# Moving the upper part of the expert token gather from the scalar engine to the vector engine, with the scalar expert loop made a hardware loop

A Trainium2 kernel in raw Bass, reviewed for correctness before it was run.

## The reference

~~~python
import math
import jax, jax.numpy as jnp
from jax import lax
import numpy as np
D_MODEL = 1024
BATCH = 1
SEQ = 128
DEPTH = 2
DEC_BATCH = 1
DEC_SEQ = 512
PAST_LEN = 128
GRID_W = 64
D_CONV = 512
CONV_WIDTH = 31
N_HEADS = 4
HEAD_DIM = 64
V_DIM = 2 * HEAD_DIM
D_QK = N_HEADS * 2 * HEAD_DIM
D_ATTN = N_HEADS * V_DIM
D_MIX = D_CONV + D_ATTN
D_IN = 2 * D_CONV + 2 * D_QK + D_ATTN
N_EXPERTS = 16
EC_FACTOR = 2
D_EXPERT = 1024
ROPE_BASE = 10000.0
ROPE_AXIS = HEAD_DIM // 2
EPS = 1e-6
Q_BLOCK = 128
kernel_name = "hymba_conformer_diffattn_ec_dit_step"
def rms_norm(x, g):
    x32 = x.astype(jnp.float32)
    y = x32 * lax.rsqrt(jnp.mean(x32 * x32, axis=-1, keepdims=True) + EPS)
    return y.astype(x.dtype) * g
def modulation(cvec, w_mod, b_mod):
    m = jax.nn.silu(cvec) @ w_mod + b_mod
    return jnp.split(m, 6, axis=-1)
def axial_rope_tables(T):
    rows = T // GRID_W
    row = jnp.repeat(jnp.arange(rows, dtype=jnp.float32), GRID_W)
    col = jnp.tile(jnp.arange(GRID_W, dtype=jnp.float32), rows)
    inv = ROPE_BASE ** (-jnp.arange(0, ROPE_AXIS, 2, dtype=jnp.float32) / ROPE_AXIS)
    ar = row[:, None] * inv
    ac = col[:, None] * inv
    shp = (1, T, 1, 1, ROPE_AXIS // 2)
    return (jnp.cos(ar).reshape(shp), jnp.sin(ar).reshape(shp),
            jnp.cos(ac).reshape(shp), jnp.sin(ac).reshape(shp))
def rotate_half_pairs(x, cos, sin):
    n = x.shape[-1] // 2
    x1, x2 = x[..., :n], x[..., n:]
    cos = cos.astype(x.dtype)
    sin = sin.astype(x.dtype)
    return jnp.concatenate([x1 * cos - x2 * sin, x2 * cos + x1 * sin], axis=-1)
def apply_axial_rope(x, rope):
    cos_r, sin_r, cos_c, sin_c = rope
    return jnp.concatenate([rotate_half_pairs(x[..., :ROPE_AXIS], cos_r, sin_r),
                            rotate_half_pairs(x[..., ROPE_AXIS:], cos_c, sin_c)], axis=-1)
def diff_attention(q, k, v, lam):
    B, S = q.shape[0], q.shape[1]
    nb = S // Q_BLOCK
    qb = q.reshape(B, nb, Q_BLOCK, N_HEADS, 2, HEAD_DIM).transpose(1, 0, 2, 3, 4, 5)
    scale = HEAD_DIM ** -0.5
    def one_block(qi):
        s = jnp.einsum('bqhcd,bkhcd->bchqk', qi, k).astype(jnp.float32) * scale
        p = jax.nn.softmax(s, axis=-1)
        a = p[:, 0] - lam * p[:, 1]
        return jnp.einsum('bhqk,bkhv->bqhv', a.astype(v.dtype), v)
    o = lax.map(one_block, qb)
    return o.transpose(1, 0, 2, 3, 4).reshape(B, S, N_HEADS, V_DIM)
def conv_module(a, g, conv_w, conv_b, ln_g, ln_b):
    u = a * jax.nn.sigmoid(g)
    u = lax.conv_general_dilated(
        u, conv_w[:, None, :].astype(u.dtype), window_strides=(1,),
        padding=[(CONV_WIDTH // 2, CONV_WIDTH // 2)],
        dimension_numbers=('NWC', 'WIO', 'NWC'), feature_group_count=D_CONV) + conv_b
    u32 = u.astype(jnp.float32)
    mu = jnp.mean(u32, axis=-1, keepdims=True)
    var = jnp.mean((u32 - mu) ** 2, axis=-1, keepdims=True)
    un = ((u32 - mu) * lax.rsqrt(var + EPS)).astype(u.dtype) * ln_g + ln_b
    return jax.nn.silu(un)
def expert_choice(h, w_router, w_gate, w_up, w_down):
    B, T, D = h.shape
    C = EC_FACTOR * T // N_EXPERTS
    aff = jax.nn.softmax(jnp.einsum('btd,de->bte', h, w_router).astype(jnp.float32), axis=-1)
    gsel, idx = lax.top_k(aff.transpose(0, 2, 1), C)
    xs = jax.vmap(lambda hb, ib: hb[ib])(h, idx)
    hid = jax.nn.silu(jnp.einsum('becd,edf->becf', xs, w_gate)) * jnp.einsum('becd,edf->becf', xs, w_up)
    ye = jnp.einsum('becf,efd->becd', hid, w_down) * gsel[..., None].astype(h.dtype)
    return jax.vmap(lambda yb, ib: jnp.zeros((T, D), yb.dtype).at[ib.reshape(-1)].add(yb.reshape(-1, D)))(ye, idx)
def trunk_layer(x, cvec, layer_idx, rope, ctx_k, ctx_v, norm1_g, w_mod, b_mod, w_in, conv_w, conv_b,
                conv_ln_g, conv_ln_b, lambda_q1, lambda_k1, lambda_q2, lambda_k2, subln_g, w_out,
                norm2_g, w_router, w_gate, w_up, w_down):
    B, T, _ = x.shape
    sh1, sc1, g1, sh2, sc2, g2 = modulation(cvec, w_mod, b_mod)
    h = rms_norm(x, norm1_g) * (1 + sc1) + sh1
    z = h @ w_in
    conv_a, conv_g, q, k, v = jnp.split(
        z, [D_CONV, 2 * D_CONV, 2 * D_CONV + D_QK, 2 * D_CONV + 2 * D_QK], axis=-1)
    q = q.reshape(B, T, N_HEADS, 2, HEAD_DIM)
    k = k.reshape(B, T, N_HEADS, 2, HEAD_DIM)
    v = v.reshape(B, T, N_HEADS, V_DIM)
    if rope is None:
        keys, vals = k, v
    else:
        q = apply_axial_rope(q, rope)
        keys = jnp.concatenate([apply_axial_rope(k, rope), ctx_k.astype(k.dtype)], axis=1)
        vals = jnp.concatenate([v, ctx_v.astype(v.dtype)], axis=1)
    lam_init = 0.8 - 0.6 * math.exp(-0.3 * layer_idx)
    lam = (jnp.exp(jnp.sum(lambda_q1.astype(jnp.float32) * lambda_k1.astype(jnp.float32)))
           - jnp.exp(jnp.sum(lambda_q2.astype(jnp.float32) * lambda_k2.astype(jnp.float32))) + lam_init)
    o = diff_attention(q, keys, vals, lam)
    o = rms_norm(o, subln_g) * (1.0 - lam_init)
    mix = jnp.concatenate([conv_module(conv_a, conv_g, conv_w, conv_b, conv_ln_g, conv_ln_b),
                           o.reshape(B, T, D_ATTN)], axis=-1)
    x = x + g1 * (mix @ w_out)
    h2 = rms_norm(x, norm2_g) * (1 + sc2) + sh2
    x = x + g2 * expert_choice(h2, w_router, w_gate, w_up, w_down)
    return x, k, v
def setup_inputs(seed: int = 0) -> dict:
    key = jax.random.key(seed)
    ks = jax.random.split(key, 32)
    def nrm(k, shape, scale):
        return jax.random.normal(k, shape, jnp.float32) * scale
    gain = lambda k, shape: 1.0 + nrm(k, shape, 0.01)
    return {
        "x_prompt": nrm(ks[0], (BATCH, SEQ, D_MODEL), 1.0),
        "x_sample": nrm(ks[1], (DEC_BATCH, DEC_SEQ, D_MODEL), 1.0),
        "c": nrm(ks[2], (DEC_BATCH, D_MODEL), 1.0),
        "cache_k": nrm(ks[3], (DEC_BATCH, DEPTH, PAST_LEN, N_HEADS, 2, HEAD_DIM), 1.0),
        "cache_v": nrm(ks[4], (DEC_BATCH, DEPTH, PAST_LEN, N_HEADS, V_DIM), 1.0),
        "c_ctx": nrm(ks[5], (D_MODEL,), 1.0),
        "norm1_g": gain(ks[6], (DEPTH, D_MODEL)),
        "w_mod": nrm(ks[7], (DEPTH, D_MODEL, 6 * D_MODEL), 0.5 * D_MODEL ** -0.5),
        "b_mod": nrm(ks[8], (DEPTH, 6 * D_MODEL), 0.02),
        "w_in": nrm(ks[9], (DEPTH, D_MODEL, D_IN), D_MODEL ** -0.5),
        "conv_w": nrm(ks[10], (DEPTH, CONV_WIDTH, D_CONV), CONV_WIDTH ** -0.5),
        "conv_b": nrm(ks[11], (DEPTH, D_CONV), 0.02),
        "conv_ln_g": gain(ks[12], (DEPTH, D_CONV)),
        "conv_ln_b": nrm(ks[13], (DEPTH, D_CONV), 0.02),
        "lambda_q1": nrm(ks[14], (DEPTH, HEAD_DIM), 0.1),
        "lambda_k1": nrm(ks[15], (DEPTH, HEAD_DIM), 0.1),
        "lambda_q2": nrm(ks[16], (DEPTH, HEAD_DIM), 0.1),
        "lambda_k2": nrm(ks[17], (DEPTH, HEAD_DIM), 0.1),
        "subln_g": gain(ks[18], (DEPTH, V_DIM)),
        "w_out": nrm(ks[19], (DEPTH, D_MIX, D_MODEL), D_MIX ** -0.5),
        "norm2_g": gain(ks[20], (DEPTH, D_MODEL)),
        "w_router": nrm(ks[21], (DEPTH, D_MODEL, N_EXPERTS), D_MODEL ** -0.5),
        "w_gate": nrm(ks[22], (DEPTH, N_EXPERTS, D_MODEL, D_EXPERT), D_MODEL ** -0.5),
        "w_up": nrm(ks[23], (DEPTH, N_EXPERTS, D_MODEL, D_EXPERT), D_MODEL ** -0.5),
        "w_down": nrm(ks[24], (DEPTH, N_EXPERTS, D_EXPERT, D_MODEL), D_EXPERT ** -0.5),
        "final_norm_g": gain(ks[25], (D_MODEL,)),
    }
def reference(x_prompt, x_sample, c, cache_k, cache_v, c_ctx, norm1_g, w_mod, b_mod, w_in, conv_w,
              conv_b, conv_ln_g, conv_ln_b, lambda_q1, lambda_k1, lambda_q2, lambda_k2, subln_g,
              w_out, norm2_g, w_router, w_gate, w_up, w_down, final_norm_g):
    rope = axial_rope_tables(x_sample.shape[1])
    c_ctx_vec = c_ctx[None, None, :]
    c_lat = c[:, None, :]
    xp, xs = x_prompt, x_sample
    new_k, new_v = [], []
    for l in range(DEPTH):
        w = (norm1_g[l], w_mod[l], b_mod[l], w_in[l], conv_w[l], conv_b[l], conv_ln_g[l], conv_ln_b[l],
             lambda_q1[l], lambda_k1[l], lambda_q2[l], lambda_k2[l], subln_g[l], w_out[l], norm2_g[l],
             w_router[l], w_gate[l], w_up[l], w_down[l])
        xp, kp, vp = trunk_layer(xp, c_ctx_vec, l, None, None, None, *w)
        new_k.append(kp)
        new_v.append(vp)
        xs, _, _ = trunk_layer(xs, c_lat, l, rope, cache_k[:, l], cache_v[:, l], *w)
    y_prompt = rms_norm(xp, final_norm_g)
    y_sample = rms_norm(xs, final_norm_g)
    new_cache_k = jnp.stack(new_k, axis=1)
    new_cache_v = jnp.stack(new_v, axis=1)
    return (y_prompt, y_sample, new_cache_k, new_cache_v)
_drawn_inputs = setup_inputs
def setup_inputs(seed=0):
    import zlib
    import numpy as np
    out = dict(_drawn_inputs(seed))
    spreads = {}
    factors = {'norm1_g': 5.74,
     'conv_b': 6.766,
     'conv_ln_g': 8.0,
     'conv_ln_b': 8.0,
     'lambda_k2': 2.717,
     'subln_g': 8.0,
     'norm2_g': 6.4,
     'final_norm_g': 5.554}
    for name, (base, spread) in spreads.items():
        noise = np.random.default_rng([zlib.crc32(name.encode()), seed]).standard_normal(out[name].shape)
        drawn = base * np.exp(spread * noise) if base else spread * noise
        out[name] = __import__('jax').numpy.asarray(drawn.astype(out[name].dtype))
    for name, factor in factors.items():
        out[name] = (out[name] * factor).astype(out[name].dtype)
    return out
~~~

## The kernel before

This version passed the check below.

Parts that the change does not touch are left out, as marked.

~~~python
import math
from contextlib import ExitStack
import numpy as np
import concourse.bass as bass
from concourse import mybir
D = 1024
DEPTH = 2
N_CTX, N_LAT, PAST = 128, 512, 128
N_TOK = N_CTX + N_LAT
H, HD = 4, 64
VD = 2 * HD
D_CONV, TAPS = 512, 31
GRID_W = 64
ROPE_BASE, ROPE_AXIS = 10000.0, HD // 2
EXPERTS, D_EXP = 16, 1024
CAP_CTX, CAP_LAT = 2 * N_CTX // EXPERTS, 2 * N_LAT // EXPERTS
CAP = CAP_LAT + CAP_CTX
EPS = 1e-6
P = 128
KD = D // P
TILES = N_TOK // P
CH = D_CONV // P
HALO = TAPS // 2
U_LEN = HALO + N_CTX + HALO + N_LAT + HALO
C_LEN = N_CTX + HALO + N_LAT
LAT0 = N_CTX + HALO
BANK = 512
UNIT = KD * BANK
SLOTS = 6
MAP_STEP = BANK + 3 * P
MOD_ORDER = (0, 1, 2, 3, 4, 5, 10, 11, 6, 7, 8, 9)
MOD_FIRST = 4
BLK = BANK // P
HALF = P // 2
STRIP = P // 4
PROJ_ORDER = (0, 1, 3, 2, 4)
BLOCKS = 4 * BLK + TILES
BLOCK_LIST = ((0, 0), (1, 0), (0, 1), (1, 1), (0, 2), (0, 3), (1, 2), (1, 3)) + tuple(
    (i, b) for i in (2, 3) for b in range(BLK))
PROJ_SLOTS = ((0, 1), (2, 3))
MOD_SLOTS = ((2, 3), (1, 0))
UNIT_SLOTS = ((2, 3, 4, 5, 1, 0), (1, 0, 4, 5, 3, 2))
OUT_SLOTS = ((1, 0), (3, 2))
MOD_LIST = ([(0, m) for m in MOD_ORDER] + [(1, m) for m in MOD_ORDER[:MOD_FIRST]],
            [(1, m) for m in MOD_ORDER[MOD_FIRST:]])
MOD_EARLY = (MOD_FIRST, 0)
MOD_BLOCK = 8
MOD_GROUP = 4
MOD_COLS = 2 * MOD_GROUP
ATT = TILES * H
OUT_TILES = (1, 2, 3, 4, 0)
TOP_ROUNDS = CAP // 8
PICK_SPLIT = 40
PICK_LOAD = 8
# ... lines 55 to 60 left out
def build(nc, x_prompt, x_sample, c, cache_k, cache_v, c_ctx, norm1_g, w_mod, b_mod, w_in, conv_w, conv_b,
# ... lines 62 to 65 left out
    ALU, ACT = mybir.AluOpType, mybir.ActivationFunctionType
    AX = mybir.AxisListType.X
    lam_init = [0.8 - 0.6 * math.exp(-0.3 * l) for l in range(DEPTH)]
    ctx = ExitStack()
    with ctx:
        def sb(name, shape, dt=f32):
            return ctx.enter_context(nc.sbuf_tensor(name, shape, dt))
        def signal(name, per_layer=0, unit=1):
            return Signal(ctx.enter_context(nc.semaphore(name)), per_layer, unit)
        x_res = nc.dram_tensor("x_res", (N_TOK, D), f32, kind="Internal").ap()
        picks = nc.dram_tensor("picks", (EXPERTS, CAP), u32, kind="Internal").ap()
# ... lines 77 to 157 left out
        ps = ctx.enter_context(nc.psum_tensor("ps", [P, 8, BANK], f32))
# ... lines 159 to 268 left out
        def tokens(t):
            return slice(t * P, (t + 1) * P)
        def picks_of(engine, e, at, n):
            src = top_i[0:1, at:at + n] if e == 0 else pick_row[:, e * CAP + at:e * CAP + at + n]
            return nc.values_load_multi_w_load_instructions(
                src, engines=[engine], min_val=0, max_val=(N_LAT if at < CAP_LAT else N_CTX) - 1,
                skip_runtime_bounds_check_because="max_index counts within the row that it searched")[1]
        def picked_row(j, pick):
            rows = mix[:, :, N_CTX:N_TOK] if j < CAP_LAT else mix[:, :, 0:N_CTX]
            return rows[:, :, bass.ds(pick, 1)]
# ... lines 279 to 294 left out
        def _(sp):
# ... lines 296 to 317 left out
            for l in range(DEPTH):
# ... lines 319 to 351 left out
                for i in range(6):
# ... lines 353 to 362 left out
                    expert_unit(l, 0, i)
                sp.wait_ge(*top_round.at(l, TOP_ROUNDS))
                sp.dma_start(picks, top_i).then_inc(picks_stored.sem, 16)
                sp.wait_ge(*picks_stored.at(l, 1))
                sp.dma_start(pick_row, picks.rearrange("(a e) n -> a (e n)", a=1)).then_inc(picks_loaded.sem, 16)
                with sp.Fori(1, EXPERTS) as e:
                    for i in range(6):
# ... lines 370 to 377 left out
        def _(pe):
# ... lines 379 to 432 left out
            for l in range(DEPTH):
# ... lines 434 to 658 left out
                def gate_up(e, b):
                    pe.wait_ge(*picked_lo_ready.at(l, e + 1))
                    pe.wait_ge(*picked_hi_ready.at(l, e + 1))
                    for i in range(4):
                        pe.wait_ge(*expert_loaded[i].at(l, e + 1))
                        w = ring[:, UNIT_SLOTS[l][i], :].rearrange("p (k n) -> p k n", k=KD // 2)
                        for f in range(KD):
                            for kk in range(KD // 2):
                                k = (i // 2) * (KD // 2) + kk
                                for c in range(2):
                                    o = f * P + c * HALF
                                    last = nc.tensor.matmul(
                                        ps[c * HALF:(c + 1) * HALF, 2 * (i % 2) + f // BLK,
                                           f % BLK * CAP:(f % BLK + 1) * CAP],
                                        w[:, kk, o:o + HALF], picked_t[:, b, k, :],
                                        start=(k == 0 and f % BLK == 0), stop=(k == KD - 1 and f % BLK == BLK - 1))
                        last.then_inc(expert_used.sem, 1)
                def down(e):
                    for half in range(2):
# ... lines 678 to 680 left out
                        for d in range(KD):
                            for kk in range(KD // 2):
                                k = half * (KD // 2) + kk
                                for c in range(2):
                                    o = d * P + c * HALF
                                    last = nc.tensor.matmul(
                                        ps[c * HALF:(c + 1) * HALF, 4 + d // BLK, d % BLK * CAP:(d % BLK + 1) * CAP],
                                        w[:, kk, o:o + HALF], hid[:, k, :],
                                        start=(k == 0 and d % BLK == 0), stop=(k == KD - 1 and d % BLK == BLK - 1))
                            if half == 1 and d == BLK - 1:
                                last.then_inc(result_lo_done.sem, 1)
                        last.then_inc(expert_used.sem, 1)
                def result_transposes(e):
# ... lines 694 to 697 left out
                    last.then_inc(result_back.sem, 1)
                with nc.Fori(0, EXPERTS // 2, engines=[mybir.EngineType.PE], hint_back_edge=True) as pair:
                    for b in range(2):
                        gate_up(2 * pair + b, b)
# ... lines 702 to 705 left out
        def _(act):
# ... lines 707 to 717 left out
            def copy_mod_rows(l, group):
                act.wait_ge(*mod_rows_done.at(l, (group + 1) * MOD_GROUP))
                if l + group > 0:
                    act.wait_ge(*mod_cols_done.at(l, group))
                nc.scalar.activation(mod_rows, ps[:, 6, :], ACT.Copy).then_inc(mod_rows_copied.sem, 1)
            def block_mod_rows(l, n):
                u = mod_at(l, n)
                if u is not None and u % MOD_GROUP == MOD_GROUP - 1:
                    copy_mod_rows(l, u // MOD_GROUP)
            for l in range(DEPTH):
# ... lines 728 to 742 left out
                if MOD_EARLY[l]:
                    for t in range(TILES):
                        square_tile(t)
                    for t in range(TILES):
                        act.wait_ge(*x_transposed.at(l, t + 1))
                        nc.scalar.activation(mix[:, 4:KD, tokens(t)],
                                             ps[:, 2 * (t % 3) + 1, :].rearrange("p (k n) -> p k n", k=4), ACT.Copy)\
                          .then_inc(h_hi_ready.sem, 1)
                    copy_mod_rows(l, 0)
# ... lines 752 to 758 left out
                else:
                    for t in range(3):
                        square_tile(t)
                    for t in range(TILES):
                        h_hi(t)
                        if t + 3 < TILES:
                            square_tile(t + 3)
                for n, (i, b) in enumerate(BLOCK_LIST):
                    lat, con = ps[:, 2 * (n % 3), :], ps[:, 2 * (n % 3) + 1, 0:N_CTX]
                    act.wait_ge(*proj_done.at(l, n + 1))
                    if i == 0:
                        if b == 0:
                            act.wait_ge(*halo_zero.at(l, 1))
                        nc.scalar.activation(u[:, b, HALO + LAT0:HALO + LAT0 + N_LAT], lat, ACT.Copy)
                        last = nc.scalar.activation(u[:, b, HALO:HALO + N_CTX], con, ACT.Copy)
                    elif i == 1:
                        if b >= 2:
                            act.wait_ge(*glu_ready.at(l, b - 1))
                        nc.scalar.activation(conv_tmp[:, b % 2, LAT0:C_LEN], lat, ACT.Sigmoid)
                        last = nc.scalar.activation(conv_tmp[:, b % 2, 0:N_CTX], con, ACT.Sigmoid)
                    else:
                        dst, scale = (k_t, 1.0) if i == 2 else (q_t, HD ** -0.5)
                        nc.scalar.activation(dst[:, b, N_CTX:N_TOK], lat, ACT.Copy, scale=scale)
                        last = nc.scalar.activation(dst[:, b, 0:N_CTX], con, ACT.Copy, scale=scale)
                    last.then_inc(proj_copied.sem, 1)
                    block_mod_rows(l, n)
# ... lines 785 to 799 left out
                for t in range(TILES):
                    n = 4 * BLK + t
                    act.wait_ge(*proj_done.at(l, n + 1))
                    nc.scalar.activation(v_tok[:, t, :], ps[:, 2 * (n % 3), :], ACT.Copy).then_inc(proj_copied.sem, 1)
                    block_mod_rows(l, n)
                    if t == 2 and l == 0:
                        act.wait_ge(*lam_summed.at(0, 1))
                        nc.scalar.activation(lam_e[:], lam_e[:], ACT.Exp).then_inc(lam_exped.sem, 1)
# ... lines 808 to 812 left out
                act.wait_ge(*glu_ready.at(l, CH))
                nc.scalar.activation(key_rows, ps[:, 6, :], ACT.Copy).then_inc(keys_copied.sem, 1)
                def store_cache():
                    act.wait_ge(*proj_copied.at(l, 4 * BLK + 1))
# ... lines 817 to 837 left out
                def mix_o(t):
                    act.wait_ge(*o_transposed.at(l, t + 1))
                    nc.scalar.activation(mix[:, CH:KD, tokens(t)], ps[:, 6, :].rearrange("p (h n) -> p h n", h=H),
                                         ACT.Copy, scale=sub_cols[:, l:l + 1]).then_inc(o_mixed.sem, 1)
                exps(0)
                exps(1)
                store_cache()
                for s in range(ATT):
                    n = N_TOK if s >= H else N_CTX
                    if s > H and s % H == 3:
                        mix_o(s // H - 1)
                    act.wait_ge(*a_transposed.at(l, s + 1))
                    if s > 0:
                        act.wait_ge(*pv_done.at(l, s))
                    nc.scalar.activation(a_col[:, 0:n], ps[:, 6:8, :].rearrange("p b n -> p (b n)")[:, 0:n], ACT.Copy)\
                      .then_inc(a_col_ready.sem, 1)
                    if s + 2 < ATT:
                        exps(s + 2)
                conv_out()
                act.wait_ge(*gates_transposed.at(l, 1))
                for v in range(2):
                    for n in range(2):
                        last = nc.scalar.activation(gate1[:, v, n * BANK:(n + 1) * BANK], ps[:, 2 + 2 * v + n, :],
                                                    ACT.Copy)
                last.then_inc(gates_ready.sem, 1)
                mix_o(TILES - 1)
                act.wait_ge(*gates_transposed.at(l, 2))
                for n in range(2):
                    last = nc.scalar.activation(gate2[:, n * BANK:(n + 1) * BANK], ps[0:CAP, 4 + n, :], ACT.Copy)
                last.then_inc(gates_ready.sem, 1)
                def unit_rows(i):
                    act.wait_ge(*x2_ready.at(l, i + 1))
                    if i > 0:
                        act.wait_ge(*x2_transposed.at(l, i))
                    nc.scalar.activation(x_norm[:], x_tile[:, i % 2, :], ACT.Square,
                                         accum_out=ssq[:, TILES:TILES + 1]).then_inc(ssq2_ready.sem, 1)
                    act.wait_ge(*rstd2_ready.at(l, i + 1))
                    nc.scalar.activation(x_norm[:], x_tile[:, i % 2, :], ACT.Copy, scale=rstd[:, TILES:TILES + 1])\
                      .then_inc(unit_row_ready.sem, 1)
                def h2_hi(i):
                    v = vec(OUT_TILES[i])
                    act.wait_ge(*x2_transposed.at(l, i + 1))
                    for k in range(4, KD):
                        last = nc.scalar.activation(mix[:, k, tokens(OUT_TILES[i])], ps[:, 5, tokens(k - 4)], ACT.Identity,
                                                    scale=scale2[:, k, v:v + 1], bias=mod[:, l, 3 * KD + k, v:v + 1])
                    last.then_inc(h2_hi_ready.sem, 1)
                def router_exp(i):
                    act.wait_ge(*r_max_ready.at(l, i + 1))
                    nc.scalar.activation(r_exp[:], ps[:, 6, 0:EXPERTS], ACT.Exp, bias=r_max[:],
                                         accum_out=r_sum[:]).then_inc(r_exp_ready.sem, 1)
                unit_rows(0)
                h2_hi(0)
                for i in range(1, TILES - 1):
                    unit_rows(i)
                    router_exp(i - 1)
                    h2_hi(i)
                router_exp(TILES - 2)
                unit_rows(TILES - 1)
                h2_hi(TILES - 1)
                router_exp(TILES - 1)
                def pick_hi(e):
                    for at in range(PICK_SPLIT, CAP, PICK_LOAD):
                        if e == 0:
                            act.wait_ge(*top_round.at(l, at // 8 + 1))
                        elif e == 1 and at == PICK_SPLIT:
                            act.wait_ge(*picks_loaded.at(l, 1))
                        for j, pick in enumerate(picks_of(mybir.EngineType.Activation, e, at, PICK_LOAD), at):
                            last = nc.scalar.activation(picked_t[:, e % 2, :, j:j + 1], picked_row(j, pick), ACT.Copy)
                    last.then_inc(picked_hi_ready.sem, 1)
                pick_hi(0)
                for e in range(EXPERTS):
                    if e + 1 < EXPERTS:
                        pick_hi(e + 1)
                    for half in range(2):
                        act.wait_ge(*expert_used.at(l, e * 6 + 3))
                        nc.scalar.activation(silu_g[:, half, :].rearrange("p (f n) -> p f n", f=BLK),
                                             halves(half), ACT.Silu)\
                          .then_inc(silu_ready.sem, 1)
                    for half in range(2):
                        if half == 0:
                            act.wait_ge(*result_lo_done.at(l, e + 1))
                        else:
                            act.wait_ge(*expert_used.at(l, e * 6 + 6))
                        nc.scalar.activation(result_t[:, half * BLK:(half + 1) * BLK, :], halves(4 + half), ACT.Copy)\
                          .then_inc(result_copied.sem, 1)
            for t in range(TILES):
                act.wait_ge(*tile_loaded[t].at(DEPTH, 1))
                if t > 0:
                    act.wait_ge(*ssq_ready.at(DEPTH, t))
                nc.scalar.activation(x_tile[:, 1, :], x_all[:, t, :], ACT.Square, accum_out=ssq[:, t:t + 1])\
                  .then_inc(ssq_ready.sem, 1)
            act.wait_ge(*cache_stored.at(DEPTH - 1, 2))
        @block.vector
        def _(dve):
            steps = [0]
            def step(ins):
                ins.then_inc(dve_step.sem, 1)
                steps[0] += 1
                return steps[0]
            def own(n):
                dve.wait_ge(dve_step.sem, n)
            def setup_columns():
                dve.wait_ge(*consts_ready.at(0, 2))
                nc.vector.tensor_reduce(pair_sum[:], ident[:].rearrange("p (c n) -> p n c", c=4)[:, 0:MOD_COLS, :], AX, ALU.add)
                dve.wait_ge(*setup_transposed.at(0, 2))
                nc.vector.tensor_copy(conv_cols[:].rearrange("p l n -> p (l n)"), ps[:, 7, 0:DEPTH * TAPS * CH])
                nc.vector.tensor_copy(par_cols[:].rearrange("p l n -> p (l n)"),
                                      ps[:, 7, DEPTH * TAPS * CH:DEPTH * (TAPS * CH + C_ALL)])\
                  .then_inc(par_ready.sem, 1)
                dve.wait_ge(*par_ready.at(0, 1))
            def setup_lambda():
                dve.wait_ge(*misc_loaded.at(0, 4 * DEPTH + 3 * DEPTH + 2))
                own(step(nc.vector.tensor_tensor(lam_prod, lam_rows[:, :, 0:4:2, :], lam_rows[:, :, 1:4:2, :], ALU.mult)))
                nc.vector.tensor_reduce(lam_e[:], lam_prod, AX, ALU.add).then_inc(lam_summed.sem, 1)
            def setup_past():
                dve.wait_ge(*past_transposed.at(0, 1))
                for layer in range(DEPTH):
                    last = nc.vector.tensor_copy(past_k_t[:, layer].rearrange("p h n -> p (h n)"),
                                                 ps[:, 1 + 4 * layer, :])
                last.then_inc(past_copied.sem, 1)
            def setup_constants():
                dve.wait_ge(*lam_exped.at(0, 1))
                for l in range(DEPTH):
                    nc.vector.tensor_scalar(neg_lam[:, l:l + 1], lam_e[:, l, 1:2], lam_e[:, l, 0:1], -lam_init[l],
                                            ALU.subtract, ALU.add)
                    last = nc.vector.tensor_scalar(sub_cols[:, l:l + 1], par_cols[:, l, C_SUB:C_SUB + 1],
                                                   1.0 - lam_init[l], None, ALU.mult)
                last.then_inc(setup_copied.sem, 1)
            setup_columns()
            for l in range(DEPTH):
# ... lines 968 to 976 left out
                def gain(dst, layer, q, at):
                    g = par_cols[:, layer, at:at + KD].unsqueeze(2).to_broadcast([P, KD, 2])
                    return nc.vector.scalar_tensor_tensor(dst, mod[:, layer, q * KD:(q + 1) * KD, :], 1.0, g,
                                                          ALU.add, ALU.mult)
                def tile_mean_square(t):
                    dve.wait_ge(*ssq_ready.at(l, t + 1))
                    nc.vector.tensor_scalar(mean_sq[:, t:t + 1], ssq[:, t:t + 1], 1.0 / D, EPS,
                                            ALU.mult, ALU.add).then_inc(mean_sq_ready.sem, 1)
                def normalise(t):
                    dve.wait_ge(*rstd_ready.at(l, t + 1))
                    nc.vector.tensor_scalar(x_all[:, t, :], x_all[:, t, :], rstd[:, t:t + 1], None, ALU.mult)\
                      .then_inc(x_norm_ready.sem, 1)
                def h_lo(t):
                    dve.wait_ge(*x_transposed.at(l, t + 1))
                    v = vec(t)
                    for k in range(4):
                        last = nc.vector.tensor_scalar(mix[:, k, tokens(t)], ps[:, 2 * (t % 3), tokens(k)],
                                                       scale1[:, l, k, v:v + 1], mod[:, l, k, v:v + 1],
                                                       ALU.mult, ALU.add)
                    last.then_inc(h_lo_ready.sem, 1)
                if l > 0:
                    dve.wait_ge(*mod1_ready.at(l, 1))
                tile_mean_square(0)
                for t in range(TILES):
                    if t + 1 < TILES:
                        tile_mean_square(t + 1)
                    normalise(t)
                    if l > 0 and t > 0:
                        h_lo(t - 1)
                if l == 0:
# ... lines 1007 to 1016 left out
                    for k in range(4):
                        for v, cols in ((0, slice(0, N_CTX)), (1, slice(N_CTX, N_TOK))):
                            nc.vector.tensor_scalar(mix[:, k, cols], mix[:, k, cols], scale1[:, l, k, v:v + 1],
                                                    mod[:, l, k, v:v + 1], ALU.mult, ALU.add)\
                              .then_inc(k_lo_ready.sem, 1)
                else:
                    h_lo(TILES - 1)
                def glu(b):
                    dve.wait_ge(*proj_copied.at(l, block_no(1, b) + 1))
                    for ucol, col, n in ((HALO, 0, N_CTX), (HALO + LAT0, LAT0, N_LAT)):
                        dst = u[:, b, ucol:ucol + n]
                        last = nc.vector.tensor_tensor(dst, dst, conv_tmp[:, b % 2, col:col + n], ALU.mult)
                    last.then_inc(glu_ready.sem, 1)
                done = [0] * CH
                def taps(chunks, t0, t1):
                    for t in range(t0, t1):
                        for j in chunks:
                            w = conv_cols[:, l, t * CH + j:t * CH + j + 1]
                            src = u[:, j, t:t + C_LEN]
                            if t == 0:
                                dve.wait_ge(*glu_ready.at(l, j + 1))
                                ins = nc.vector.tensor_scalar(acc[:, j, :], src, w,
                                                              par_cols[:, l, C_CB + j:C_CB + j + 1],
                                                              ALU.mult, ALU.add)
                            else:
                                own(done[j])
                                ins = nc.vector.scalar_tensor_tensor(acc[:, j, :], src, w, acc[:, j, :],
                                                                     ALU.mult, ALU.add)
                            if t == TAPS - 1:
                                ins.then_inc(conv_ready.sem, 1)
                            else:
                                done[j] = step(ins)
                def rotate(i):
# ... lines 1050 to 1053 left out
                    own(step(last))
                    nc.vector.tensor_tensor(x, x, cos_sb[:].unsqueeze(1).to_broadcast([P, H, N_LAT]), ALU.mult)
                    own(step(nc.vector.tensor_tensor(rope_tmp, rope_tmp,
                                                     sin_sb[:].unsqueeze(1).to_broadcast([P, H, N_LAT]), ALU.mult)))
                    nc.vector.tensor_tensor(x, x, rope_tmp, ALU.add).then_inc(rope_ready.sem, 1)
                glu(0)
# ... lines 1060 to 1073 left out
                for j in range(CH):
                    for c0, c1, bank in ((LAT0, C_LEN, 1), (0, N_CTX, 3)):
                        last = nc.vector.scalar_tensor_tensor(acc[:, j, c0:c1], ps[:, bank, 0:c1 - c0], -1.0 / D_CONV,
                                                              acc[:, j, c0:c1], ALU.mult, ALU.add)
                    last.then_inc(centred.sem, 1)
                if l == 0:
# ... lines 1080 to 1084 left out
                for j in range(CH):
                    for c0, c1 in ((0, N_CTX), (LAT0, C_LEN)):
                        last = nc.vector.tensor_tensor(acc[:, j, c0:c1], acc[:, j, c0:c1], conv_rstd[:, c0:c1], ALU.mult)
                    last.then_inc(conv_normed.sem, 1)
                first, units = MOD_EARLY[l], len(MOD_LIST[l])
# ... lines 1090 to 1107 left out
                def o_norm(t):
                    b = t % 2
                    own(step(nc.vector.tensor_tensor(o_sq[:], o_tok[:, b], o_tok[:, b], ALU.mult)))
                    own(step(nc.vector.tensor_reduce(o_ss[:, b, :], o_sq[:], AX, ALU.add)))
                    nc.vector.tensor_scalar(o_ss[:, b, :], o_ss[:, b, :], 1.0 / VD, EPS, ALU.mult, ALU.add)\
                      .then_inc(o_mean_sq_ready.sem, 1)
                def o_scale(t):
                    b = t % 2
                    dve.wait_ge(*o_rstd_ready.at(l, t + 1))
                    nc.vector.tensor_tensor(o_tok[:, b], o_tok[:, b],
                                            o_rstd[:, b, :].unsqueeze(2).to_broadcast([P, H, VD]), ALU.mult)\
                      .then_inc(o_normed.sem, 1)
                def take_o(s):
                    dve.wait_ge(*pv_done.at(l, s + 1))
                    nc.vector.tensor_scalar(o_tok[:, (s // H) % 2, s % H, :], ps[:, 7, tokens(1)],
                                            row_r[:, s % 3, 0:1], None, ALU.mult)\
                      .then_inc(o_copied.sem, 1)
                    if s % H == H - 1:
# ... lines 1126 to 1129 left out
                for s in range(ATT):
# ... lines 1131 to 1134 left out
                    own(step(nc.vector.scalar_tensor_tensor(row_c[:, b:b + 1], row_sum[:, b, 0:1], neg_lam[:, l:l + 1],
                                                            row_r[:, s % 3, 1:2], ALU.mult, ALU.mult)))
                    nc.vector.scalar_tensor_tensor(a_row[:, b, 0:n], prob[:, b, 1, 0:n], row_c[:, b:b + 1],
                                                   prob[:, b, 0, 0:n], ALU.mult, ALU.add)\
                      .then_inc(a_ready.sem, 1)
                    if s + 2 < ATT:
                        row_max(s + 2)
                    if s > 0:
                        take_o(s - 1)
                    if s > H and s % H == 1:
                        o_scale(s // H - 1)
                    if s == H:
# ... lines 1147 to 1150 left out
                def x2(i):
# ... lines 1152 to 1155 left out
                    y = ps[:, 2 * b:2 * b + 2, :].rearrange("p b n -> p (b n)")
                    own(step(nc.vector.tensor_tensor(out_tmp, y, gate1[:, vec(OUT_TILES[i]), :], ALU.mult)))
                    dve.wait_ge(*x_loaded[b].at(l, i // 2 + 1))
                    nc.vector.tensor_tensor(x_tile[:, b, :], x_tile[:, b, :], out_tmp, ALU.add)\
                      .then_inc(x2_ready.sem, 1)
                def mean_square(i):
                    dve.wait_ge(*ssq2_ready.at(l, i + 1))
                    nc.vector.tensor_scalar(mean_sq[:, TILES:TILES + 1], ssq[:, TILES:TILES + 1], 1.0 / D, EPS,
                                            ALU.mult, ALU.add).then_inc(mean_sq2_ready.sem, 1)
                def h2_lo(i):
                    dve.wait_ge(*x2_transposed.at(l, i + 1))
                    v = vec(OUT_TILES[i])
                    for k in range(4):
                        last = nc.vector.tensor_scalar(mix[:, k, tokens(OUT_TILES[i])], ps[:, 4, tokens(k)], scale2[:, k, v:v + 1],
                                                       mod[:, l, 3 * KD + k, v:v + 1], ALU.mult, ALU.add)
                    last.then_inc(h2_lo_ready.sem, 1)
                def router_max(i):
# ... lines 1173 to 1175 left out
                def affinity(i):
                    dve.wait_ge(*r_exp_ready.at(l, i + 1))
                    own(step(nc.vector.reciprocal(r_sum[:], r_sum[:])))
                    nc.vector.tensor_scalar(aff[:], r_exp[:], r_sum[:], None, ALU.mult).then_inc(aff_ready.sem, 1)
                def take_aff(i):
                    dve.wait_ge(*aff_transposed.at(l, i + 1))
# ... lines 1182 to 1184 left out
                def top_rounds(cols, at, rounds, n):
                    left = aff_t[:, cols]
                    for r in rounds:
                        i = at + 8 * r
                        own(step(nc.vector.max(top_v[:, i:i + 8], left)))
                        nc.vector.max_index(top_i[:, i:i + 8], top_v[:, i:i + 8], left).then_inc(top_round.sem, 1)
                        if r + 1 == n:
                            dve.wait_ge(*top_round.at(l, i // 8 + 1))
                        else:
                            own(step(nc.vector.match_replace(left, top_v[:, i:i + 8], left, -1.0)))
# ... lines 1195 to 1197 left out
                x2(0)
                mean_square(0)
                x2(1)
                for i in range(last):
                    h2_lo(i)
                    if i + 1 < last:
                        mean_square(i + 1)
                    if i + 2 < last:
                        x2(i + 2)
                    if i > 0:
                        take_aff(i - 1)
                    router_max(i)
                    affinity(i)
                take_aff(last - 1)
                top_latent(0, 1)
                x2(last)
                top_latent(1, 2)
                mean_square(last)
                top_latent(2, 3)
                h2_lo(last)
                top_latent(3, 5)
                router_max(last)
                top_latent(5, 6)
                affinity(last)
                top_latent(6, CAP_LAT // 8)
                take_aff(last)
                top_rounds(slice(0, N_CTX), CAP_LAT, range(CAP_CTX // 8), CAP_CTX // 8)
                own(step(nc.vector.tensor_copy(top_f, top_i)))
                nc.vector.tensor_scalar_add(top_f[:, 0:CAP_LAT], top_f[:, 0:CAP_LAT], float(N_CTX))\
                  .then_inc(top_ready.sem, 1)
                dve.wait_ge(*top_transposed.at(l, 1))
                nc.vector.tensor_copy(row_idx[:], ps[0:CAP, 4, 0:EXPERTS])
                nc.vector.tensor_copy(gsel[:], ps[0:CAP, 5, 0:EXPERTS]).then_inc(result_taken.sem, 1)
                dve.wait_ge(*result_taken.at(l, 1))
                def gated_hidden(e):
                    for half in range(2):
                        dve.wait_ge(*expert_used.at(l, e * 6 + 4))
                        dve.wait_ge(*silu_ready.at(l, e * 2 + half + 1))
                        nc.vector.tensor_tensor(hid[:, half * BLK:(half + 1) * BLK, :],
                                                silu_g[:, half, :].rearrange("p (f n) -> p f n", f=BLK),
                                                halves(2 + half), ALU.mult).then_inc(hid_ready.sem, 1)
                def gated_result(e):
                    dve.wait_ge(*result_back.at(l, e + 1))
                    dve.wait_ge(*residual_written[0].at(l, e + 3))
                    nc.vector.scalar_tensor_tensor(added, ps[0:CAP, 6:8, :].rearrange("p b n -> p (b n)"),
                                                   gsel[:, bass.ds(e, 1)], gate2[:], ALU.mult, ALU.mult)\
                      .then_inc(result_taken.sem, 1)
                with dve.Fori(0, EXPERTS) as e:
                    gated_hidden(e)
                    gated_result(e)
            def last_mean_square(t):
                dve.wait_ge(*ssq_ready.at(DEPTH, t + 1))
                nc.vector.tensor_scalar(mean_sq[:, t:t + 1], ssq[:, t:t + 1], 1.0 / D, EPS, ALU.mult, ALU.add)\
                  .then_inc(mean_sq_ready.sem, 1)
            dve.wait_ge(*gain_loaded.at(0, 1))
            last_mean_square(0)
            for t in range(TILES):
                if t + 1 < TILES:
                    last_mean_square(t + 1)
                dve.wait_ge(*rstd_ready.at(DEPTH, t + 1))
                nc.vector.scalar_tensor_tensor(x_all[:, t, :], x_all[:, t, :], rstd[:, t:t + 1], x_norm[:],
                                               ALU.mult, ALU.mult).then_inc(y_ready.sem, 1)
        @block.gpsimd
        def _(pool):
            steps = [0]
            def step(ins):
                ins.then_inc(pool_step.sem, 1)
                steps[0] += 1
                return steps[0]
            def own(n):
                pool.wait_ge(pool_step.sem, n)
            def inv_sqrt(dst, src, ready):
                nc.gpsimd.tensor_tensor(dst, src, neg_half[:, 0:src.shape[1]], ALU.pow).then_inc(ready.sem, 1)
            nc.gpsimd.memset(eps[:], EPS)
            nc.gpsimd.memset(neg_half[:], -0.5)
            own(step(nc.gpsimd.memset(ident[:], 0.0)))
            nc.gpsimd.affine_select(out=ident[:], in_=ident[:], compare_op=ALU.not_equal, fill=1.0, base=0,
                                    pattern=[[-1, P]], channel_multiplier=1).then_inc(consts_ready.sem, 1)
            nc.gpsimd.memset(cond_silu[:], 0.0)
            nc.gpsimd.memset(ones[:], 1.0).then_inc(consts_ready.sem, 1)
            def load_x(dst, l, t, loaded):
                src = input_rows(t) if l == 0 else x_res[tokens(t), :]
                pool.dma_start(dst, src).then_inc(loaded.sem, 16)
            def load_misc():
                for l in range(DEPTH):
                    for f, src in enumerate((lambda_q1, lambda_k1, lambda_q2, lambda_k2)):
                        pool.dma_start(lam_rows[:, l, f, :], src[l:l + 1, :].to_broadcast([P, HD]))\
                            .then_inc(misc_loaded.sem, 16)
                    pool.dma_start(past_k[:, l, :], cache_k[0, l].rearrange("t h c d -> t (h c d)"))\
                        .then_inc(misc_loaded.sem, 16)
                    pool.dma_start(past_v[:, l, :], cache_v[0, l].rearrange("t h d -> t (h d)"))\
                        .then_inc(misc_loaded.sem, 16)
                    pool.dma_start(router[:, l], w_router[l].rearrange("(k p) e -> p k e", p=P))\
# ... lines 1291 to 1293 left out
            for l in range(DEPTH):
# ... lines 1295 to 1325 left out
                def pick_lo(e):
                    for at in range(0, PICK_SPLIT, PICK_LOAD):
                        if e == 0:
                            pool.wait_ge(*top_round.at(l, at // 8 + 1))
                        elif e == 1 and at == 0:
                            pool.wait_ge(*picks_loaded.at(l, 1))
                        for j, pick in enumerate(picks_of(mybir.EngineType.Pool, e, at, PICK_LOAD), at):
                            last = nc.gpsimd.tensor_copy(picked_t[:, e % 2, :, j:j + 1], picked_row(j, pick))
                    last.then_inc(picked_lo_ready.sem, 1)
                pool.wait_ge(*h2_lo_ready.at(l, TILES))
# ... lines 1336 to 1343 left out
                for e in range(EXPERTS):
                    pool.wait_ge(*residual_written[0].at(l, 3 + e))
                    pool.wait_ge(*result_taken.at(l, e + 2))
                    nc.gpsimd.indirect_dma_start(
                        out=x_res, out_offset=bass.IndirectOffsetOnAxis(ap=row_idx[:, e:e + 1], axis=0),
                        in_=added, in_offset=None, compute_op=ALU.add)\
                      .then_inc(residual_written[0].sem, 16)
# ... lines 1351 to 1358 left out
_INS = ['x_prompt', 'x_sample', 'c', 'cache_k', 'cache_v', 'c_ctx', 'norm1_g', 'w_mod', 'b_mod', 'w_in', 'conv_w',
        'conv_b', 'conv_ln_g', 'conv_ln_b', 'lambda_q1', 'lambda_k1', 'lambda_q2', 'lambda_k2', 'subln_g', 'w_out',
        'norm2_g', 'w_router', 'w_gate', 'w_up', 'w_down', 'final_norm_g']
_OUTS = [((1, N_CTX, D), 'float32'), ((1, N_LAT, D), 'float32'), ((1, DEPTH, N_CTX, H, 2, HD), 'float32'),
# ... lines 1363 to 1371 left out
def kernel(**inputs):
    import numpy as _np
    import concourse.bacc as _bacc
    from concourse import mybir as _mybir
    from concourse.bass_utils import run_bass_kernel_spmd as _run
    nc = _bacc.Bacc("TRN2", target_bir_lowering=False, num_devices=1)
    given = {name: _np.ascontiguousarray(inputs[name]) for name in _INS}
    given["rope_cos"], given["rope_sin"] = rope_constants()
    arrays, args = {}, []
    for name, a in given.items():
        arrays[f"in_{name}_dram"] = a
        args.append(nc.dram_tensor(f"in_{name}_dram", a.shape, _mybir.dt.from_np(a.dtype), kind="ExternalInput").ap())
    for i, (shape, dtype) in enumerate(_OUTS):
        dt = _mybir.dt.from_np(_np.dtype(dtype))
        args.append(nc.dram_tensor(f"out_{i}_dram", shape, dt, kind="ExternalOutput").ap())
# ... lines 1387 to 1390 left out
~~~

## The change

For every expert after the first, columns `PICK_SPLIT` to `CAP` of `picked_t` are now gathered by the vector engine with `tensor_copy`, which should cost less per small copy than a ScalarE activation. Expert 0 stays on the scalar engine, because the vector engine is still busy with the top-k rounds then. The scalar expert loop no longer needs token indices, so it becomes `act.Fori`. The vector loop is unrolled so that it can gather expert e + 1 ahead of the gating of expert e.

~~~diff
--- before.py
+++ after.py
@@ -894,21 +894,14 @@
                 router_exp(TILES - 2)
                 unit_rows(TILES - 1)
                 h2_hi(TILES - 1)
                 router_exp(TILES - 1)
-                def pick_hi(e):
-                    for at in range(PICK_SPLIT, CAP, PICK_LOAD):
-                        if e == 0:
-                            act.wait_ge(*top_round.at(l, at // 8 + 1))
-                        elif e == 1 and at == PICK_SPLIT:
-                            act.wait_ge(*picks_loaded.at(l, 1))
-                        for j, pick in enumerate(picks_of(mybir.EngineType.Activation, e, at, PICK_LOAD), at):
-                            last = nc.scalar.activation(picked_t[:, e % 2, :, j:j + 1], picked_row(j, pick), ACT.Copy)
-                    last.then_inc(picked_hi_ready.sem, 1)
-                pick_hi(0)
-                for e in range(EXPERTS):
-                    if e + 1 < EXPERTS:
-                        pick_hi(e + 1)
+                for at in range(PICK_SPLIT, CAP, PICK_LOAD):
+                    act.wait_ge(*top_round.at(l, at // 8 + 1))
+                    for j, pick in enumerate(picks_of(mybir.EngineType.Activation, 0, at, PICK_LOAD), at):
+                        last = nc.scalar.activation(picked_t[:, 0, :, j:j + 1], picked_row(j, pick), ACT.Copy)
+                last.then_inc(picked_hi_ready.sem, 1)
+                with act.Fori(0, EXPERTS) as e:
                     for half in range(2):
                         act.wait_ge(*expert_used.at(l, e * 6 + 3))
                         nc.scalar.activation(silu_g[:, half, :].rearrange("p (f n) -> p f n", f=BLK),
                                              halves(half), ACT.Silu)\
@@ -1239,11 +1232,20 @@
                 def gated_result(e):
                     dve.wait_ge(*result_back.at(l, e + 1))
                     dve.wait_ge(*residual_written[0].at(l, e + 3))
                     nc.vector.scalar_tensor_tensor(added, ps[0:CAP, 6:8, :].rearrange("p b n -> p (b n)"),
-                                                   gsel[:, bass.ds(e, 1)], gate2[:], ALU.mult, ALU.mult)\
+                                                   gsel[:, e:e + 1], gate2[:], ALU.mult, ALU.mult)\
                       .then_inc(result_taken.sem, 1)
-                with dve.Fori(0, EXPERTS) as e:
+                def pick_hi(e):
+                    if e == 1:
+                        dve.wait_ge(*picks_loaded.at(l, 1))
+                    for at in range(PICK_SPLIT, CAP, PICK_LOAD):
+                        for j, pick in enumerate(picks_of(mybir.EngineType.DVE, e, at, PICK_LOAD), at):
+                            last = nc.vector.tensor_copy(picked_t[:, e % 2, :, j:j + 1], picked_row(j, pick))
+                    last.then_inc(picked_hi_ready.sem, 1)
+                for e in range(EXPERTS):
+                    if e + 1 < EXPERTS:
+                        pick_hi(e + 1)
                     gated_hidden(e)
                     gated_result(e)
             def last_mean_square(t):
                 dve.wait_ge(*ssq_ready.at(DEPTH, t + 1))
~~~

## The check

The check is the build for the chip, then a run in the instruction-level simulator with its race detector on. The run must end, and the outputs must be finite and agree with the reference within bounds. The ways it can end:

A. it passes
B. a data race: two accesses to the same memory (SBUF, PSUM or DRAM) that nothing orders, a PSUM bank conflict among them
C. a semaphore race: a wait that different increments can meet, or an increment or clear that is not ordered with a wait and can change what the wait sees
D. deadlock or hang: instructions wait on each other for ever, whether the build finds the cycle, the simulator stops, or the run times out
E. NaN or inf turns up in an output or on the way
F. wrong values: finite, but they differ from the reference by more than the check allows
G. a read of memory that was never written or still holds another tile's data, or an access out of bounds
H. the build refuses the kernel: no space, an operand or instruction that the hardware rules do not allow, or a check of the builder such as low-precision accumulation
I. the chip stops the program with an error

## The review, before the run

**Counts.** `picked_hi_ready` gets one increment per layer from ACT (expert 0) and fifteen from DVE (experts 1 to 15). That is 16 per layer, as before. PE waits for e + 1 in `gate_up`, so the totals agree and no wait starves.

**Order of those increments (least trust).** Before, ACT alone incremented `picked_hi_ready`, in program order, so the count named the expert. Now two engines do.
- ACT increments after waiting on `top_round` up to round 10 and copying expert 0's 40 columns.
- DVE runs `pick_hi(1)` before `gated_hidden(0)`. Its relevant waits before that are `top_transposed`, its own `result_taken`, and `picks_loaded`.
- `picks_loaded` comes from SP, which waits on `top_round` and `picks_stored`. `top_transposed` comes from PE after `top_ready`. In the code shown, none of these depends on ACT's expert 0 copies.
- The first DVE wait that implies `gate_up(0)` ran is `expert_used.at(l, e * 6 + 4)` in `gated_hidden(0)`, after the increment for expert 1.

PE's wait in `gate_up(0)` is for layer base + 1. ACT's increment or DVE's increment for expert 1 can meet it. In the second case PE multiplies `picked_t[:, 0]` while ACT may still be writing columns 40 to 79.

Timing probably favours ACT: DVE must sit through a store to `picks` and a reload (about 2 µs fixed cost each, per the Trainium skill's "DMA: Bandwidth & Descriptors") and then 40 loads and copies. That is timing, not ordering, and a race detector should report an ambiguous wait. Elsewhere the kernel keeps separate counters per engine (`h_lo_ready`/`h_hi_ready`, `picked_lo_ready`/`picked_hi_ready`). The same pattern recurs in layer 1.

**Reuse of `picked_t`.** `pick_hi(e + 1)` overwrites the half that `gate_up(e - 1)` read. DVE has passed `gated_hidden(e - 1)`, which waits for the fourth unit of that expert. Safe. Pool writes disjoint columns 0 to 39.

**Reads of `mix` on DVE.** ACT's `h2_hi` half is ordered through the router matmuls and `r_exp_ready`; DVE's own `h2_lo` half is ordered through PE. Layer 1's rewrite by ACT follows `expert_used` of expert 15, hence the last gather. Safe.

**`pick_row` and `top_i`.** DVE waits on `picks_loaded` at e == 1, and later experts follow in program order. Layer 1's reload waits on layer 1's `top_round`, which DVE issues after its layer 0 loads. Safe.

**Deadlock.** DVE now blocks on `picks_loaded` before `gated_hidden(0)`. That DMA needs only SP and the finished top rounds. Previously `gated_hidden(0)` already waited on `silu_ready`, which sat behind the same wait on ACT. In later trips `pick_hi(e + 1)` precedes the work that `gate_up(e + 1)` follows. No cycle.

**`silu_g`, `hid`, `result_t`, PSUM banks 0 to 7.** Waits and order are unchanged. ACT's `silu_g` rewrite follows `expert_used` e*6+6 of the previous expert, so DVE has finished reading.

**Build.** `act.Fori` uses register-valued waits like those of the old `dve.Fori`. `gsel[:, e:e + 1]` is now static. A DVE copy with a register offset resembles the earlier dynamic `gsel` read. The table load for Silu inside a loop block is a small risk.

**Numerics.** The gather remains a plain copy with the same indices and split: 40 to 63 latent, 64 to 79 context.

Chances: A 0.16, B 0.08, C 0.66, D 0.03, E 0.01, F 0.02, G 0.01, H 0.02, I 0.01.

Forecast: C.

## The result

The version failed with a semaphore race.

~~~text
SemaphoreRace: DVE (I-6841) increments semaphore 206:picked_hi_ready from 1 to 2 and is not ordered after PE (I-1510)'s wait for it >= 1, which can be met by Activation (I-4987) (incremented it to 1) and also by this update: on hardware the wait may pass after either.
~~~

## The repair

A later version passed the same check. Against the failing version:

~~~diff
--- before.py
+++ after.py
@@ -1232,18 +1232,19 @@
                 def gated_result(e):
                     dve.wait_ge(*result_back.at(l, e + 1))
                     dve.wait_ge(*residual_written[0].at(l, e + 3))
                     nc.vector.scalar_tensor_tensor(added, ps[0:CAP, 6:8, :].rearrange("p b n -> p (b n)"),
                                                    gsel[:, e:e + 1], gate2[:], ALU.mult, ALU.mult)\
                       .then_inc(result_taken.sem, 1)
                 def pick_hi(e):
                     if e == 1:
                         dve.wait_ge(*picks_loaded.at(l, 1))
+                        dve.wait_ge(*picked_hi_ready.at(l, 1))
                     for at in range(PICK_SPLIT, CAP, PICK_LOAD):
                         for j, pick in enumerate(picks_of(mybir.EngineType.DVE, e, at, PICK_LOAD), at):
                             last = nc.vector.tensor_copy(picked_t[:, e % 2, :, j:j + 1], picked_row(j, pick))
                     last.then_inc(picked_hi_ready.sem, 1)
                 for e in range(EXPERTS):
                     if e + 1 < EXPERTS:
                         pick_hi(e + 1)
                     gated_hidden(e)
                     gated_result(e)
~~~

## Why

**The lines.** In the failing version two engines increment `picked_hi_ready`. The scalar engine does it once per layer, after copying expert 0's columns 40 to 79 into `picked_t[:, 0]`. The vector engine does it for experts 1 to 15, in `last.then_inc(picked_hi_ready.sem, 1)` at the end of `pick_hi`. PE reads the count as an expert number: `pe.wait_ge(*picked_hi_ready.at(l, e + 1))`. In layer 0 that is a wait for 1 before expert 0's matmuls.

**Why the count no longer names the expert.** Before the change, ACT made all sixteen increments in program order, so the value 1 could only mean expert 0. Afterwards DVE runs `pick_hi(1)` before `gated_hidden(0)`. What holds it back there is chiefly `picks_loaded`, which SP's DMA raises after the tenth `top_round`. ACT's copies for expert 0 also start from `top_round`. Both paths come from `top_round` (ACT's groups of eight wait for rounds 6 to 10), and neither waits for the other in the code shown.

So two histories are allowed:
- ACT first, 0 to 1, then DVE, 1 to 2. PE's wait is met by the right increment.
- DVE first, 0 to 1. PE's wait for 1 passes and `gate_up(0)` may read columns that ACT is still writing.

The message matches the first history. Activation (I-4987) took the count to 1, and DVE (I-6841) took it from 1 to 2, which makes it DVE's first increment, the one for expert 1. The tool objects that this increment is "not ordered after" PE's wait for 1, which it could therefore also have met. The run took the harmless order, so the report concerns missing order and no bad value was observed.

**Why only the first trip of a layer is exposed.** DVE's next increment, for expert 2, comes after `gated_hidden(0)`. That waits on `expert_used` (PE is past its first wait) and on `silu_ready`, which ACT raises after its own increment. From there program order on DVE carries the meaning of the count.

**The repair.** One line is added: `dve.wait_ge(*picked_hi_ready.at(l, 1))`, under `if e == 1`. DVE now makes expert 1's copies and increment only after ACT's increment. Only ACT can satisfy that wait, because DVE's own increments for the layer follow it in program order. DVE's increment is still not ordered after PE's wait, but it can no longer supply the first count. In layer 0 any value of at least 1 now implies that expert 0's scalar copies are done.

This is a cure, because the wait adds the missing order between the two producers. The price is that DVE may stand idle until ACT finishes its forty copies. A separate semaphore for ACT's part would also remove the ambiguity; not run.

**What is unrelated.** `act.Fori`, the unrolled DVE loop and the static `gsel[:, e:e + 1]` are unchanged in the version that passed.

**What is not settled.** The body of `Signal` is left out. The reading that `at(l, n)` adds a per-layer base of 16 to n is inferred from its use. The message covers the first counts only. That layer 1 had the same hole follows from the code and is not reported.

## On a chip

The fault is real on a chip: the tool says "on hardware the wait may pass after either", and the Trainium skill's "Trainium Architecture — The Big Picture" says that engines run in parallel and synchronise only through semaphores. If DVE came first, PE could multiply columns 40 to 79 of `picked_t[:, 0]` before ACT wrote them, in layer 1 using whatever that half last held (expert 14's columns of layer 0, if no other buffer shares the memory; the declaration is left out), and give wrong values. How often that order would occur is not shown; in the simulated run ACT came first.

## The review in hindsight

The review was right about the fault and the letter. The step that decided it was to ask who increments `picked_hi_ready` after the change, and then to list DVE's waits before its first increment: "none of these depends on ACT's expert 0 copies". It did not stop at the totals, which agree at 16 per layer and would have looked safe.

It also kept timing apart from ordering: "Timing probably favours ACT". The message bears this out, since Activation made the first increment and the detector still objected.

One point could have been sharper. The review says that the first DVE wait implying `gate_up(0)` ran is in `gated_hidden(0)`, but it does not draw the conclusion that this wait, with `silu_ready`, closes every later trip. That would have confined the fault to one increment per layer and pointed at a one-line repair.

## What to carry to other kernels

When part of a job moves to another engine, list every engine that increments each semaphore the job touches. If two do, a count names an event only when every set of increments that can reach that count includes the event's own; a matching total does not show that.
For each wait, ask whether some subset of the increments other than the intended one could reach its value. If so, candidate remedies are to make the second producer wait for the first, as the version that passed does, or to give each producer its own semaphore and have the consumer wait on each; check every wait again afterwards.
